# Paired expert-weight loads: two streaming slots filled by one DMA, with a matching feature order in the token gather

A Trainium2 kernel in raw Bass, reviewed for correctness before it was run.

## The reference

~~~python
import jax, jax.numpy as jnp
from jax import lax
import numpy as np
D_MODEL = 1024
BATCH = 1
SEQ = 256
DEPTH = 2
D_MIX = D_MODEL
D_POOL = D_MIX // 2
POOL_WINDOWS = (2, 4, 8, 16)
N_POOL_GROUPS = len(POOL_WINDOWS)
POOL_GROUP_DIM = D_POOL // N_POOL_GROUPS
D_ATTN = D_MIX - D_POOL
NA_HEAD_DIM = 32
NA_HEADS = D_ATTN // NA_HEAD_DIM
D_IN = D_POOL + 3 * D_ATTN
GRID_W = 64
NA_KH_MAX = 8
NA_KW = 16
D_FF = 4 * D_MODEL
N_EXPERTS = 8
TOP_K = 2
D_FF_EXPERT = (7 * D_MODEL) // 2
MOE_BLOCK = 256
RMS_EPS = 1e-6
N_DENSE = (DEPTH + 1) // 2
N_MOE = DEPTH // 2
kernel_name = 'hybrid_pool_natten_moe_encoder'
def rmsnorm(x, g):
    xf = x.astype(jnp.float32)
    y = xf * lax.rsqrt(jnp.mean(xf * xf, axis=-1, keepdims=True) + RMS_EPS)
    return (y * g.astype(jnp.float32)).astype(x.dtype)
def pool_mixer(u, pool_w, pool_scale):
    S = u.shape[1]
    uf = u.astype(jnp.float32)
    cs = jnp.concatenate([jnp.zeros_like(uf[:, :1]), jnp.cumsum(uf, axis=1)], axis=1)
    t = np.arange(S)
    outs = []
    for g, w in enumerate(POOL_WINDOWS):
        c_lo, c_hi = g * POOL_GROUP_DIM, (g + 1) * POOL_GROUP_DIM
        lo = np.clip(t - w // 2, 0, S)
        hi = np.clip(t + w - w // 2, 0, S)
        csg = cs[:, :, c_lo:c_hi]
        win_mean = (csg[:, hi] - csg[:, lo]) / (hi - lo).astype(np.float32)[None, :, None]
        delta = (win_mean - uf[:, :, c_lo:c_hi]).astype(u.dtype)
        outs.append(jnp.einsum('bsc,cd->bsd', delta, pool_w[g]))
    return jnp.concatenate(outs, axis=-1) * pool_scale
def neighbourhood_attention(q, k, v, rpb):
    B, S = q.shape[0], q.shape[1]
    rows = S // GRID_W
    kh = min(NA_KH_MAX, rows)
    qg = (q * (NA_HEAD_DIM ** -0.5)).reshape(B, rows, GRID_W, NA_HEADS, NA_HEAD_DIM)
    kg = k.reshape(B, rows, GRID_W, NA_HEADS, NA_HEAD_DIM)
    vg = v.reshape(B, rows, GRID_W, NA_HEADS, NA_HEAD_DIM)
    cols = np.arange(GRID_W)
    c0 = np.clip(cols - NA_KW // 2, 0, GRID_W - NA_KW)
    col_idx = c0[:, None] + np.arange(NA_KW)[None, :]
    dc = col_idx - cols[:, None] + (NA_KW - 1)
    def one_row(r):
        r0 = jnp.clip(r - kh // 2, 0, rows - kh)
        k_rows = lax.dynamic_slice_in_dim(kg, r0, kh, axis=1)
        v_rows = lax.dynamic_slice_in_dim(vg, r0, kh, axis=1)
        k_nb = k_rows[:, :, col_idx]
        v_nb = v_rows[:, :, col_idx]
        q_row = lax.dynamic_index_in_dim(qg, r, axis=1, keepdims=False)
        s = jnp.einsum('bchd,bicjhd->bhcij', q_row, k_nb, preferred_element_type=jnp.float32)
        dr = r0 + jnp.arange(kh) - r + (NA_KH_MAX - 1)
        bias = rpb[:, dr[:, None, None], dc[None, :, :]]
        s = s + jnp.transpose(bias, (0, 2, 1, 3)).astype(jnp.float32)[None]
        p = jax.nn.softmax(s.reshape(B, NA_HEADS, GRID_W, kh * NA_KW), axis=-1)
        p = p.reshape(B, NA_HEADS, GRID_W, kh, NA_KW).astype(v.dtype)
        return jnp.einsum('bhcij,bicjhd->bchd', p, v_nb)
    out = lax.map(one_row, jnp.arange(rows))
    return jnp.transpose(out, (1, 0, 2, 3, 4)).reshape(B, S, D_ATTN)
def swiglu(x, wg, wu, wd):
    a = jnp.einsum('bsd,df->bsf', x, wg)
    b = jnp.einsum('bsd,df->bsf', x, wu)
    return jnp.einsum('bsf,fd->bsd', jax.nn.silu(a) * b, wd)
def moe_swiglu(h, w_router, w_gate, w_up, w_down):
    B, S, D = h.shape
    T = B * S
    xt = h.reshape(T, D)
    logits = jnp.einsum('td,de->te', xt, w_router, preferred_element_type=jnp.float32)
    top_logit, top_idx = lax.top_k(logits, TOP_K)
    gates = jax.nn.softmax(top_logit, axis=-1)
    A = T * TOP_K
    e_flat = top_idx.reshape(A)
    g_flat = gates.reshape(A)
    tok_flat = jnp.repeat(jnp.arange(T, dtype=jnp.int32), TOP_K)
    order = jnp.argsort(e_flat)
    e_sorted = e_flat[order]
    counts = jnp.bincount(e_flat, length=N_EXPERTS)
    padded = (counts + MOE_BLOCK - 1) // MOE_BLOCK * MOE_BLOCK
    start = jnp.cumsum(counts) - counts
    pad_end = jnp.cumsum(padded)
    pad_start = pad_end - padded
    dest = pad_start[e_sorted] + (jnp.arange(A) - start[e_sorted])
    n_blocks = (A + MOE_BLOCK - 1) // MOE_BLOCK + N_EXPERTS
    n_rows = n_blocks * MOE_BLOCK
    row_tok = jnp.zeros((n_rows,), jnp.int32).at[dest].set(tok_flat[order])
    row_gate = jnp.zeros((n_rows,), jnp.float32).at[dest].set(g_flat[order])
    block_expert = jnp.minimum(
        jnp.searchsorted(pad_end, jnp.arange(n_blocks) * MOE_BLOCK, side='right'), N_EXPERTS - 1)
    def run_block(args):
        tok, gate, e = args
        xb = xt[tok]
        a = xb @ w_gate[e]
        b = xb @ w_up[e]
        y = (jax.nn.silu(a) * b) @ w_down[e]
        return y * gate[:, None].astype(y.dtype)
    ys = lax.map(run_block, (row_tok.reshape(n_blocks, MOE_BLOCK),
                             row_gate.reshape(n_blocks, MOE_BLOCK), block_expert))
    out = jnp.zeros((T, D), h.dtype).at[row_tok].add(ys.reshape(n_rows, D).astype(h.dtype))
    return out.reshape(B, S, D)
def setup_inputs(seed: int = 0) -> dict:
    key = jax.random.key(seed)
    ks = jax.random.split(key, 17)
    f32 = jnp.float32
    def nrm(k, shape, scale):
        return jax.random.normal(k, shape, f32) * scale
    def gain(k, shape):
        return 1.0 + 0.05 * jax.random.normal(k, shape, f32)
    return {
        'x': nrm(ks[0], (BATCH, SEQ, D_MODEL), 1.0),
        'mix_norm_pre': gain(ks[1], (DEPTH, D_MODEL)),
        'mix_norm_post': gain(ks[2], (DEPTH, D_MODEL)),
        'ffn_norm_pre': gain(ks[3], (DEPTH, D_MODEL)),
        'ffn_norm_post': gain(ks[4], (DEPTH, D_MODEL)),
        'w_in': nrm(ks[5], (DEPTH, D_MODEL, D_IN), D_MODEL ** -0.5),
        'pool_w': nrm(ks[6], (DEPTH, N_POOL_GROUPS, POOL_GROUP_DIM, POOL_GROUP_DIM), POOL_GROUP_DIM ** -0.5),
        'pool_scale': gain(ks[7], (DEPTH, D_POOL)),
        'na_rpb': nrm(ks[8], (DEPTH, NA_HEADS, 2 * NA_KH_MAX - 1, 2 * NA_KW - 1), 0.1),
        'w_out': nrm(ks[9], (DEPTH, D_MIX, D_MODEL), D_MIX ** -0.5),
        'dense_w_gate': nrm(ks[10], (N_DENSE, D_MODEL, D_FF), D_MODEL ** -0.5),
        'dense_w_up': nrm(ks[11], (N_DENSE, D_MODEL, D_FF), D_MODEL ** -0.5),
        'dense_w_down': nrm(ks[12], (N_DENSE, D_FF, D_MODEL), D_FF ** -0.5),
        'moe_router': nrm(ks[13], (N_MOE, D_MODEL, N_EXPERTS), D_MODEL ** -0.5),
        'moe_w_gate': nrm(ks[14], (N_MOE, N_EXPERTS, D_MODEL, D_FF_EXPERT), D_MODEL ** -0.5),
        'moe_w_up': nrm(ks[15], (N_MOE, N_EXPERTS, D_MODEL, D_FF_EXPERT), D_MODEL ** -0.5),
        'moe_w_down': nrm(ks[16], (N_MOE, N_EXPERTS, D_FF_EXPERT, D_MODEL), D_FF_EXPERT ** -0.5),
    }
def reference(x, mix_norm_pre, mix_norm_post, ffn_norm_pre, ffn_norm_post, w_in, pool_w,
              pool_scale, na_rpb, w_out, dense_w_gate, dense_w_up, dense_w_down,
              moe_router, moe_w_gate, moe_w_up, moe_w_down):
    B, S, _ = x.shape
    h = x
    for layer in range(DEPTH):
        hn = rmsnorm(h, mix_norm_pre[layer])
        proj = jnp.einsum('bsd,de->bse', hn, w_in[layer])
        u = proj[..., :D_POOL]
        q = proj[..., D_POOL:D_POOL + D_ATTN].reshape(B, S, NA_HEADS, NA_HEAD_DIM)
        k = proj[..., D_POOL + D_ATTN:D_POOL + 2 * D_ATTN].reshape(B, S, NA_HEADS, NA_HEAD_DIM)
        v = proj[..., D_POOL + 2 * D_ATTN:].reshape(B, S, NA_HEADS, NA_HEAD_DIM)
        y_pool = pool_mixer(u, pool_w[layer], pool_scale[layer])
        y_na = neighbourhood_attention(q, k, v, na_rpb[layer])
        mix = jnp.einsum('bse,ed->bsd', jnp.concatenate([y_pool, y_na], axis=-1), w_out[layer])
        h = h + rmsnorm(mix, mix_norm_post[layer])
        hn = rmsnorm(h, ffn_norm_pre[layer])
        j = layer // 2
        if layer % 2 == 0:
            f = swiglu(hn, dense_w_gate[j], dense_w_up[j], dense_w_down[j])
        else:
            f = moe_swiglu(hn, moe_router[j], moe_w_gate[j], moe_w_up[j], moe_w_down[j])
        h = h + rmsnorm(f, ffn_norm_post[layer])
    return h
_drawn_inputs = setup_inputs
def setup_inputs(seed=0):
    import zlib
    import numpy as np
    out = dict(_drawn_inputs(seed))
    spreads = {}
    factors = {}
    for name, (base, spread) in spreads.items():
        noise = np.random.default_rng([zlib.crc32(name.encode()), seed]).standard_normal(out[name].shape)
        drawn = base * np.exp(spread * noise) if base else spread * noise
        out[name] = __import__('jax').numpy.asarray(drawn.astype(out[name].dtype))
    for name, factor in factors.items():
        out[name] = (out[name] * factor).astype(out[name].dtype)
    return out
~~~

## The kernel before

This version passed the check below.

Parts that the change does not touch are left out, as marked.

~~~python
from contextlib import ExitStack
import concourse.bass as bass
from concourse import mybir
from concourse.alu_op_type import AluOpType as ALU
ACT = mybir.ActivationFunctionType
AX = mybir.AxisListType
F32 = mybir.dt.float32
F32R = mybir.dt.float32r
I32 = mybir.dt.int32
P = 128
D = 1024
DT = D // P
S = 256
NT = S // P
DEPTH = 2
C4 = 512
C2 = 256
HEADS = 16
HD = 32
ROWS, COLS = 4, 64
QC = 32
WIN = 40
WIN0 = 24
KWIN = 16
RPB_H, RPB_R = 15 * 31, 31
SEEN = 3 * RPB_R + (WIN - 1) + 8 + 1
WORDS = -(-4 * 4 * SEEN // 32) * 32
RW = 3 * RPB_H + SEEN
MASKED = -1e30
EPS = 1e-6
POOL_PAD = 8
FE = 3584
DBLOCKS = 4096 // C4
NE = 8
CAP = 96
PAIR = 64
ITEM_CAP = (CAP, PAIR, CAP, CAP, PAIR, CAP, CAP, PAIR)
ITEM_RANK = (0, 5, 1, 2, 6, 3, 4, 7)
EXTRA = 5
ITEMS = NE + EXTRA
FH = FE // 2
FJ = FH // 4
DJ = D // 4
FT = FH // P
Q = 32
TG = CAP // Q
GROUPS = 8
RING = 3
STAGE = 3
MIX_LOADS = 6
DENSE_LOADS = 3 * DBLOCKS
MOE0 = 2 * MIX_LOADS + DENSE_LOADS
assert 2 * MOE0 % STAGE == 0
UNIT = FE
SLOTS = 12
H_SLOT = 10
EXTRA_SLOTS = 8
def ffn_order(blocks):
    order = [("gate", 0), ("up", 0)]
    for b in range(1, blocks):
        order += [("gate", b), ("down", b - 1), ("up", b)]
    return order + [("down", blocks - 1)]
DENSE = ffn_order(DBLOCKS)
FILL_ENGINE = (0, 1, 0, 0, 0, 1, 0, 1)
FILLS = (FILL_ENGINE.count(0), FILL_ENGINE.count(1))
UNITS = 3 * DT
EXTRA_TURNS = UNITS // EXTRA_SLOTS
HALF_UNITS = DT // 2
BANKS = 2 * TG
PARTS = BANKS - 1
N_UNITS = NE * UNITS
SLOT_OF = [n % SLOTS for n in range(N_UNITS - 2)] + [SLOTS - 1, 0]
assert N_UNITS % SLOTS == 0 and H_SLOT not in SLOT_OF[N_UNITS - SLOTS + H_SLOT:]
LOADS = [SLOT_OF[:n].count(SLOT_OF[n]) + 1 for n in range(N_UNITS)]
TAKEN = [max([m for m in range(n) if SLOT_OF[m] == SLOT_OF[n]], default=-1) for n in range(N_UNITS)]
assert UNITS % EXTRA_SLOTS == 0 and HALF_UNITS * UNIT == FT * D
K_ID, K_TRI, K_ONE = 0, P, 2 * P
K_IOTA = 3 * P
K_MASK = K_IOTA + P
K_EDGE = K_MASK + 2 * WIN
K_LT = K_EDGE + 64
K_KEY = K_LT + 64
K_RANK = K_KEY + NE
K_EID = K_RANK + NE
K_CAP = K_EID + NE
K_ZERO = K_CAP + NE
K_EPS = K_ZERO + 2
K_SUM = K_EPS + 1
K_ALL = K_SUM + NE
def mixing_first_load(layer):
    return layer * (MIX_LOADS + DENSE_LOADS)
def hybrid_encoder(nc, x, mix_pre, mix_post, ffn_pre, ffn_post, w_in, pool_w, pool_scale, rpb,
                   w_out, d_gate, d_up, d_down, router, e_gate, e_up, e_down, consts, out):
    with ExitStack() as ctx:
        def sem(name):
            return ctx.enter_context(nc.semaphore(name))
        plan_top = [-(-nc.sbuf_base // 32) * 32]
        def sb(name, shape, dt=F32, over=None, skip=0):
            size = 4
            for n in shape[1:]:
                size *= n
            if over is None:
                at = plan_top[0]
                plan_top[0] += -(-size // 32) * 32
            else:
                at = addr[over] + skip
            addr[name] = at
            return nc.alloc_sbuf_tensor_at(name, shape, dt, offset=at)
        addr = {}
        bias = sb("bias", [P, HEADS * 2 * ROWS * WIN])
        qT = sb("qT", [P, 4, S])
        kT = sb("kT", [P, 4, S])
# ... lines 113 to 124 left out
        cols = sb("cols", [P, 8])
        assert addr["bias"] + 4 * UNIT * H_SLOT <= addr["h"] and addr["win_b"] <= addr["bias"] + 4 * UNIT * (H_SLOT + 1)
        sb("spare", [P, (addr["bias"] + 4 * UNIT * SLOTS - plan_top[0]) // 4])
        hs = sb("hs", [P, NT, D])
        hT_hi = sb("hT_hi", [P, DT, S], F32R)
        hT_lo = sb("hT_lo", [P, DT, S], F32R)
# ... lines 131 to 146 left out
        assert plan_top[0] <= nc.sbuf_usable_end
        prob_b = sb("prob_b", [P, 2, 4, ROWS, COLS], over="spare")
        assert addr["prob_b"] + 4 * 8 * ROWS * COLS <= addr["hs"]
        pt01 = sb("pt01", [P, 2, D], over="hs")
        assert max(4 * RW, 3 * WORDS) <= 4 * 2 * D
        rwords = [sb("rwords_a", [P, RW], over="pt23"), sb("rwords_b", [P, RW], over="ypT_lo")]
        words0 = [sb(f"words0_{k}", [P, 4 * SEEN], over="pt23", skip=WORDS * k) for k in range(3)]
        words0.append(sb("words0_3", [P, 4 * SEEN], over="ypT_lo"))
        junk = sb("junk", [P, NT, D], over="hT_lo")
        win_c = [sb(f"win_c{k}", [P, S + 2 * POOL_PAD], over=t) for k, t in enumerate(("qT", "prob"))]
        win_d = [sb(f"win_d{k}", [P, S + 2 * POOL_PAD], over=t, skip=2048) for k, t in enumerate(("qT", "prob"))]
        hT_full = sb("hT_full", [P, DT, S], over="hT_hi")
        lgT = sb("lgT", [P, S], over="poolw", skip=4 * (DT * CAP + TG * DJ))
        ypT_hi = sb("ypT_hi", [P, 4, S], F32R, over="hT_hi")
        yaT_hi = sb("yaT_hi", [P, 4, S], F32R, over="hT_lo")
        yaT_lo = sb("yaT_lo", [P, 4, S], F32R, over="hT_lo", skip=4 * 4 * S)
        dhid_hi = sb("dhid_hi", [P, 4, S], F32R, over="qT")
        dhid_lo = sb("dhid_lo", [P, 4, S], F32R, over="kT")
        dsilu = sb("dsilu", [P, 2, C4], over="vv")
        facc = sb("facc", [P, NT, D], over="prob")
        hid = sb("hid", [P, 2, TG, FJ], over="hT_hi")
        e = hid[:, :, :, :].rearrange("p h s (t r) -> p h s t r", r=Q)
        hidp = sb("hidp", [P, 2, FT, Q], over="hT_hi", skip=4 * 2 * TG * FJ)
        xT = sb("xT", [P, TG, DT, Q], over="poolw")
        y = sb("y", [P, TG, DJ], over="poolw", skip=4 * DT * CAP)
        pickw = sb("pickw", [P, NT, TG * P], over="poolw", skip=4 * (DT * CAP + TG * DJ))
        pick = sb("pick", [P, NT, CAP], over="poolw", skip=4 * (DT * CAP + TG * DJ + NT * TG * P))
        spread = sb("spread", [P, NT, TG, P], over="gpre")
        units = [sb(f"unit{k}", [P, UNIT], over="bias", skip=4 * UNIT * k) for k in range(SLOTS)]
        ident = cst[:, K_ID:K_ID + P]
        tri = cst[:, K_TRI:K_TRI + P]
        ones = cst[:, K_ONE:K_ONE + P]
        iota = cst[:, K_IOTA:K_IOTA + P]
        key_off = cst[:, K_KEY:K_KEY + NE]
        item_rank = cst[:, K_RANK:K_RANK + NE]
        numbers = cst[:, K_EID:K_EID + NE]
        caps = cst[:, K_CAP:K_CAP + NE]
        quad_sum = cst[:, K_SUM:K_SUM + NE]
        mask = cst[:, K_MASK:K_MASK + 2 * WIN].rearrange("p (b j) -> p b j", b=2)
        edge = cst[:, K_EDGE:K_EDGE + 64].rearrange("p (g s e) -> p g s e", g=4, s=2)
        before = cst[:, K_LT:K_LT + 64].rearrange("p (e f) -> p e f", e=NE)
        biasv = bias[:, :].rearrange("p (h b i j) -> p h b i j", h=HEADS, b=2, i=ROWS)
        def query_order(ap):
            v = ap.rearrange("p (r b c) -> p r b c", b=2, r=ROWS)
            a = [list(d) for d in v.ap]
            return bass.AP(v.tensor, v.offset + QC - 1, a[:-1] + [[-1, QC]])
        def token_order(ap):
            v = ap.rearrange("p (n c) -> p n c", c=QC)
            a = [list(d) for d in v.ap]
            return bass.AP(v.tensor, v.offset + QC - 1, a[:-1] + [[-1, QC]])
# ... lines 197 to 223 left out
        psum = ctx.enter_context(nc.psum_tensor("psum", [P, 8 * C4], F32))
        pa, pb, pc, pd = (psum[:, 2 * C4 * n:2 * C4 * (n + 1)] for n in range(4))
        half_landed = [sem(f"half_landed{i}") for i in range(2)]
        w_landed = [sem(f"w_landed{i}") for i in range(RING)]
        unit_landed = [sem(f"unit_landed{i}") for i in range(SLOTS)]
        unit_done = sem("unit_done")
        hi_ready = sem("hi_ready")
        first_hi = sem("first_hi")
# ... lines 232 to 317 left out
        def wait_fill(eng, layer, f):
            n = FILL_ENGINE[f]
            eng.wait_ge((fill_act, fill_dve)[n], FILLS[n] * layer + FILL_ENGINE[:f + 1].count(n))
        def word_buffer(layer, quarter):
            return rwords[quarter % 2] if layer else words0[quarter]
        def load_rwords(eng, layer, quarter):
# ... lines 324 to 327 left out
            for r in range(ROWS):
                at = first - RPB_R * r - (QC - 1)
                dst = word_buffer(layer, quarter)[QC * r:QC * (r + 1), :]
                if layer:
                    src = bass.AP(rpb.tensor, at, [[1, QC], [1, RW]])
                else:
                    src = bass.AP(rpb.tensor, at, [[1, QC], [RPB_H, 4], [1, SEEN]])
                    dst = dst.rearrange("p (h n) -> p h n", h=4)
                eng.dma_start(dst, src).then_inc(rwords_landed[layer][quarter], 16)
        def window_delta(eng, link, layer, g, bufs):
            w = 2 << g
            src, n = uT[:, g, :], S + 2 * POOL_PAD
            for k in range(g + 1):
# ... lines 341 to 343 left out
                src = dst
            at = POOL_PAD - w // 2
            mean = src[:, at:at + S]
            link(eng.tensor_scalar(mean, mean, 1.0 / w, None, ALU.mult))
            ends = bass.AP(src, mean.offset, [list(mean.ap[0]), [S - 8, 2], [1, 8]])
            link(eng.tensor_tensor(ends, ends, edge[:, g], ALU.mult))
            return eng.tensor_tensor(delta[:, g, :], mean, uT[:, g, POOL_PAD:POOL_PAD + S], ALU.subtract)
        MH = 2 * MOE0
        def quad(j):
            return slice(Q * j, Q * (j + 1))
        def bank(half, s):
            return (pa, pb, pc)[s][:, half * C4:half * C4 + FJ]
        def ready_count(i, half, s, groups):
            return i * BANKS + (half * TG + (TG if s == groups - 1 else s + 1))
        def bank_step(s, groups):
            return TG - s if s == groups - 1 else 1
        def bank_count(half, s, groups):
            return half * TG + s + 1 if groups == TG else (1, 3, 5)[2 * half + s]
        def count_step(half, s, groups):
            return 1 if groups == TG or half == s == 0 else 2
        def unit_slot(i, u):
            return SLOT_OF[i * UNITS + u] if isinstance(i, int) else u % EXTRA_SLOTS
        def unit_loads(i, u):
            if isinstance(i, int):
                return LOADS[i * UNITS + u]
            return (i - NE) * EXTRA_TURNS + (SLOT_OF.count(u % EXTRA_SLOTS) + u // EXTRA_SLOTS + 1)
        def ends(i):
            return i * 2 - 6
        gather_out = (pa[:, 0:DJ], pa[:, C4:C4 + DJ], pa[:, DJ:2 * DJ])
        down_out = (pd[:, 0:DJ], pd[:, C4:C4 + DJ], pd[:, DJ:2 * DJ])
        comb_out = (pb[:, 0:C4], pb[:, C4:2 * C4], pc[:, 0:C4], pc[:, C4:2 * C4])
        last_out = (pc[:, 0:C4], pc[:, C4:2 * C4], pd[:, 0:C4], pd[:, C4:2 * C4])
        end_out = ((pa[:, 0:DJ], pa[:, C4:C4 + DJ], pb[:, 0:DJ], pb[:, C4:C4 + DJ]),
                   (pc[:, 0:DJ], pc[:, C4:C4 + DJ], pd[:, 0:DJ], pd[:, C4:C4 + DJ]))
        def by_bank(ap):
            return ap.rearrange("p (b n) -> p b n", b=4)
        total = [psum[:, 4 * C4 * t:4 * C4 * (t + 1)].rearrange("p (b n) -> p b n", b=4)[:, :, 0:DJ] for t in range(NT)]
        block = ctx.enter_context(nc.Block())
        @block.sync
        def _(sp):
            sp.dma_start(h[:, :, :], x[0].rearrange("(t p) n -> p t n", p=P)).then_inc(x_landed, 16)
            sp.dma_start(gpre[:, :], mix_pre[0].partition_broadcast(P)).then_inc(gpre0_landed, 16)
            sp.dma_start(ident, consts[:, K_ID:K_ID + P]).then_inc(ident_landed, 16)
            def load(seq, src, tiles):
                if seq >= RING:
                    sp.wait_ge(split_ready, 2 * (seq - RING) + 2)
                dst = ring[:, seq % RING, :].rearrange("p (t n) -> p t n", t=tiles)
# ... lines 391 to 399 left out
                    load_rwords(sp, 0, 1)
                if seq == 2:
                    load_rwords(sp, 0, 2)
                    load_rwords(sp, 0, 3)
            def by_tile(w):
                return w.rearrange("(t p) n -> p t n", p=P)
            for layer in range(DEPTH):
                s0 = mixing_first_load(layer)
                wi, wo = by_tile(w_in[layer]), by_tile(w_out[layer])
                for j, c in enumerate((1, 2, 3, 0)):
                    load(s0 + j, wi[:, :, c * C4:(c + 1) * C4], DT)
                load(s0 + 4, wo[:, 4:8, :], 4)
                load(s0 + 5, wo[:, 0:4, :], 4)
                if layer == 0:
                    for j, (what, b) in enumerate(DENSE):
                        cut = slice(b * C4, (b + 1) * C4)
                        if what == "down":
                            load(MIX_LOADS + j, by_tile(d_down[0, cut]), 4)
                        else:
                            w = d_gate if what == "gate" else d_up
                            load(MIX_LOADS + j, by_tile(w[0])[:, :, cut], DT)
            def load_unit(i, expert, u):
                part, v = u // DT, u % DT
                if part == 2:
                    src = e_down[0, expert].rearrange("e (h p t) n -> p (e h) (t n)", h=2, p=P)
                    at = v % HALF_UNITS * UNIT
                    src = src[:, v // HALF_UNITS, at:at + UNIT]
                else:
                    src = (e_gate, e_up)[part][0, expert].rearrange("e (t p) n -> p (e t) n", p=P)[:, v, :]
                slot = unit_slot(i, u)
                sp.dma_start(units[slot][:, :], src).then_inc(unit_landed[slot], 16)
            zeroth = slice(0, 1)
            sp.wait_ge(scored, GROUPS * DEPTH - 1)
            load_unit(0, zeroth, 0)
            sp.wait_ge(scored, GROUPS * DEPTH)
            load_unit(0, zeroth, 1)
            sp.wait_ge(pv_done, GROUPS * DEPTH)
            sp.wait_ge(delta_ready, 3 * DEPTH)
            for u in range(2, 5):
                sp.wait_ge(split_ready, 2 * (MOE0 - 4 + u))
                load_unit(0, zeroth, u)
            for u in range(5, 9):
                sp.wait_ge(half_done, MH - max(7 - u, 0))
                load_unit(0, zeroth, u)
            sp.wait_ge(rms_post, 2 * 3)
            load_unit(0, zeroth, 9)
            sp.wait_ge(h_parked, 16 * NT)
            sp.wait_ge(hs_ready, 2 * 4)
            load_unit(0, zeroth, 10)
            sp.wait_ge(logits_done, 1)
            load_unit(0, zeroth, 11)
            for u in range(SLOTS, UNITS):
                sp.wait_ge(unit_done, TAKEN[u] + 1)
                load_unit(0, zeroth, u)
            sp.wait_ge(order_ready, 1)
            for i in range(1, NE):
                expert = bass.ds(sp.value_load(order[0:1, i:i + 1], min_val=0, max_val=NE - 1), 1)
                for u in range(UNITS):
                    sp.wait_ge(unit_done, TAKEN[i * UNITS + u] + 1)
                    load_unit(i, expert, u)
            sp.wait_ge(unit_done, max(n for n in range(N_UNITS) if SLOT_OF[n] == H_SLOT) + 1)
            sp.dma_start(h[:, :, :], out[0].rearrange("(t p) n -> p t n", p=P)).then_inc(h_back, 16)
            sp.dma_start(gpost[:, :], ffn_post[1].partition_broadcast(P)).then_inc(gpost_back, 16)
            sp.wait_ge(plan_ready, 1)
            extra = sp.value_load(plan[0:1, 7:8], min_val=0, max_val=EXTRA)
            with sp.Fori(0, EXTRA) as n:
                with sp.If(n < extra):
                    expert = bass.ds(sp.value_load(plan[0:1, bass.ds(n, 1)], min_val=0, max_val=NE - 1), 1)
                    for u in range(UNITS):
                        sp.wait_ge(unit_done, (n + NE) * UNITS + max(u - EXTRA_SLOTS + 1, 0))
                        load_unit(n + NE, expert, u)
            for t in range(NT):
                sp.wait_ge(h_ready, 2 * 3 + t + 1)
                sp.dma_start(out[0, t * P:(t + 1) * P, :], h[:, t, :]).then_inc(out_landed, 16)
            sp.wait_ge(out_landed, 16 * NT)
        @block.gpsimd
        def _(pool):
            steps = [0]
            def link(ins):
                steps[0] += 1
                ins.then_inc(pool_step, 1)
# ... lines 481 to 490 left out
            def build_bias(layer):
                for quarter in range(4):
                    pool.wait_ge(rwords_landed[layer][quarter], 64)
                    for b in range(2):
                        at = word_buffer(layer, quarter)[:, 8 - 8 * b:]
                        words = bass.AP(at.tensor, at.offset,
                                        [list(at.ap[0]), [RPB_H if layer else SEEN, 4], [RPB_R, ROWS], [1, WIN]])
                        m = mask[:, b, :].unsqueeze(1).unsqueeze(1).broadcast_to([P, 4, ROWS, WIN])
                        first = 8 * (quarter // 2) + quarter % 2
# ... lines 500 to 509 left out
            def plan_items():
# ... lines 511 to 533 left out
                def compare(dst, a, b, op):
                    link(pool.tensor_tensor(dst, a, b, ALU.subtract))
                    link(pool.tensor_scalar(dst, dst, 0.0, None, op))
                pool.wait_ge(slots_ready, 1)
                link(pool.tensor_scalar(key, cnt, float(NE), None, ALU.mult))
                link(pool.tensor_tensor(key, key, key_off, ALU.add))
                compare(big, by_expert(key), key.unsqueeze(2).broadcast_to([P, NE, NE]), ALU.is_gt)
# ... lines 541 to 552 left out
                compare(extras, item_count, caps, ALU.is_gt)
                link(pool.tensor_scalar(tmp8, item_count, -float(CAP), None, ALU.add))
                compare(tmp8, tmp8, caps, ALU.is_gt)
                link(pool.tensor_tensor(extras, extras, tmp8, ALU.add))
                link(pool.tensor_scalar(tmp, item_slot, 0.5, None, ALU.add))
                compare(te(rho), te(tmp), per_item(caps), ALU.is_gt)
                link(pool.tensor_scalar(tmp, tmp, -float(CAP), None, ALU.add))
                compare(te(tmp), te(tmp), per_item(caps), ALU.is_gt)
                link(pool.tensor_tensor(rho, rho, tmp, ALU.add))
# ... lines 562 to 567 left out
                link(pool.tensor_tensor(te(item), te(rho), per_item(base), ALU.add))
                link(pool.tensor_scalar(tmp, rho, 0.5, None, ALU.is_gt))
                link(pool.tensor_tensor(item, item, tmp, ALU.mult))
                own = f(320, 16)
                for n in range(EXTRA):
                    for src, dst in ((slots, item_pos), (item_gates, item_gate)):
                        link(pool.tensor_scalar(own, item, float(n + 1), None, ALU.is_equal))
                        link(pool.tensor_tensor(own, own, src, ALU.mult))
                        sum_last(dst[:, :, NE + n:NE + n + 1], te(own), NE)
                    link(pool.tensor_scalar(tmp8, inc, n + 0.5, None, ALU.is_lt))
                    sum_last(row[:, n:n + 1], tmp8, NE)
                link(pool.tensor_scalar(item_pos[:, :, NE:ITEMS], item_pos[:, :, NE:ITEMS], -1.0, None, ALU.add))
                if EXTRA < 7:
                    link(pool.memset(row[:, EXTRA:7], 0.0))
                link(pool.tensor_scalar(row[:, 0:7], row[:, 0:7], float(NE - 1), None, ALU.min))
                for n in range(EXTRA):
                    compare(tmp8, numbers, row[:, n:n + 1].broadcast_to([P, NE]), ALU.is_equal)
# ... lines 585 to 623 left out
        def _(pe):
# ... lines 625 to 670 left out
            def mixing(layer):
# ... lines 672 to 767 left out
                for f in range(4):
                    if f == 0:
                        open_half(2 * layer, (pc[:, 0:C2], pc[:, C2:C4]), h0)
                        continue
                    fill(f, 0)
                    if f == 3:
# ... lines 774 to 802 left out
            def dense():
# ... lines 804 to 824 left out
                for j, (what, b) in enumerate(DENSE):
                    if what == "down" and b == DBLOCKS - 1:
                        last_down(j, b)
                        continue
                    for c in range(2):
                        if what == "down":
# ... lines 831 to 835 left out
                        else:
# ... lines 837 to 840 left out
                            if (j, c) == (0, 0):
                                open_half(1, (bank[:, 0:S], bank[:, S:2 * S]), h0)
                                continue
                            for f in range(2):
                                for dt in range(DT):
# ... lines 846 to 862 left out
                ins.then_inc(logits_tp, 1)
                keep_busy(pc, ident, cst[:, 0:S], 2)
                pe.wait_ge(sel0_ready, 1)
                sel0 = rt[:, 70:72]
                mm(pa[:, C4:C4 + 2], tri, sel0, start=True, stop=False, skip_group_check=True)
                mm(pa[:, C4 + 1:C4 + 2], ones, sel0[:, 0:1], start=False, stop=True, skip_group_check=True).then_inc(
                    count0_done, 1)
                keep_busy(pc, ident, cst[:, 0:S], 2)
                gather(0, TG)
                pe.wait_ge(sel_ready, 1)
                sel = rt[:, 16:32].rearrange("p (t e) -> p t e", t=NT)
                mm(pb[:, C4:C4 + NE], tri, sel[:, 0], start=True, stop=True)
                mm(pb[:, C4 + NE:C4 + 2 * NE], ones, sel[:, 0], start=True, stop=False)
                mm(pb[:, C4 + NE:C4 + 2 * NE], tri, sel[:, 1], start=False, stop=True)
                mm(pb[:, C4 + 2 * NE:C4 + 3 * NE], ones, sel[:, 0], start=True, stop=False)
                mm(pb[:, C4 + 2 * NE:C4 + 3 * NE], ones, sel[:, 1], start=False, stop=True).then_inc(count_done, 1)
            def gather(i, groups):
                pe.wait_ge(pick_ready, i + 1)
                for s in range(groups):
                    for t in range(NT):
                        for j in range(4):
                            blocks = hs[:, t, :].rearrange("p (b j a) -> p b j a", j=4, a=Q)[:, :, j, :]
                            ins = mm(gather_out[s][quad(j)], pick[:, t, Q * s:Q * (s + 1)], blocks,
                                     start=t == 0, stop=t == NT - 1)
                ins.then_inc(gather_done, 1)
            def combine(i, groups, outs):
                pe.wait_ge(y_act, i + 1)
                pe.wait_ge(spread_ready, i + 1)
                for t in range(NT):
                    for s in range(groups):
                        for j in range(4):
                            ins = mm(outs[j][:, t * DJ:(t + 1) * DJ], spread[quad(j), t, s, :], y[quad(j), s, :],
                                     start=s == 0, stop=s == groups - 1)
                ins.then_inc(comb_done, 1)
            def combine_end(i, groups):
                pe.wait_ge(y_act, i + 1)
                pe.wait_ge(spread_ready, i + 1)
                for t in range(NT):
                    if t:
                        for j in range(2, 4):
                            mm(end_out[t][j], ident, facc[:, t, j * DJ:(j + 1) * DJ], start=True, stop=False,
                               skip_group_check=True)
                    for s in range(groups):
                        for j in range(4):
                            ins = mm(end_out[t][j], spread[quad(j), t, s, :], y[quad(j), s, :],
                                     start=False, stop=s == groups - 1, skip_group_check=True)
                    ins.then_inc(comb_done, 1)
            def sum_so_far(i):
                pe.wait_ge(facc_done, ends(i))
                for t in range(NT):
                    for j in range(4 - 2 * t):
                        mm(end_out[t][j], ident, facc[:, t, j * DJ:(j + 1) * DJ], start=True, stop=False,
                           skip_group_check=True)
            def turn_picks(i, groups, bank):
                pe.wait_ge(pickw_ready, i + 1)
                for t in range(NT):
                    for s in range(groups):
                        ins = pe.transpose(bank[:, t * C4 + s * P:t * C4 + (s + 1) * P], pickw[:, t, s * P:(s + 1) * P],
                                           ident)
                ins.then_inc(spread_tp, 1)
            def expert_item(i, groups, before, after, first=False, last=False, extra=False):
                def landed(u):
                    pe.wait_ge(unit_landed[unit_slot(i, u)], unit_loads(i, u) * 16)
                def project_tokens(dt, u, half, s):
                    w = units[unit_slot(i, u)]
                    for j in range(4):
                        at = half * FH + j * FJ
                        ins = mm(bank(half, s)[quad(j)], xT[:, s, dt, :], w[:, at:at + FJ],
                                 start=dt == 0, stop=dt == DT - 1)
                    return ins
                def project_hidden(half, u, tiles, s):
                    for t in tiles:
                        for j in range(4):
                            at = t * D + j * DJ
                            w = units[unit_slot(i, u + at // UNIT)][:, at % UNIT:at % UNIT + DJ]
                            ins = mm(down_out[s][quad(j)], e[:, half, s, t, :], w, start=half == t == 0 and s != 2,
                                     stop=half == 1 and t == FT - 1, skip_group_check=s == 2)
                    return ins
                if not first:
                    pe.wait_ge(facc_done, ends(i) if extra else i)
                if extra:
                    gather(i, groups)
                pe.wait_ge(x_ready, i + 1)
                for dt in range(DT):
                    landed(dt)
                    for half in range(2):
                        for s in range(groups):
# ... lines 950 to 952 left out
                            if dt == DT - 1 and (half, s) != (1, groups - 1):
                                ins.then_inc(gate_done, count_step(half, s, groups))
                    ins.then_inc(unit_done, 1)
                    if last and dt == 1:
                        combine(i - 1, before, last_out)
# ... lines 958 to 960 left out
                for dt in range(DT):
                    u = DT + dt
                    landed(u)
                    for half in range(2):
                        for s in range(groups):
# ... lines 966 to 968 left out
                            if dt == DT - 1 and (half, s) != (1, groups - 1):
                                ins.then_inc(up_done, count_step(half, s, groups))
                    ins.then_inc(unit_done, 1)
                if not first:
                    pe.wait_ge(y_act, i)
                for v in range(0, DT, 2):
                    half, u = v // HALF_UNITS, 2 * DT + v
                    h0 = 2 * DT + half * HALF_UNITS
                    row = 7 * (v % HALF_UNITS) // 2
                    landed(u)
                    for s in range(groups):
                        if v % HALF_UNITS == 0:
                            pe.wait_ge(e_ready, ready_count(i, half, s, groups))
                        project_hidden(half, h0, range(row, row + 3), s)
                    if v == HALF_UNITS:
                        if not (first or last or extra):
                            combine(i - 1, before, comb_out)
# ... lines 986 to 991 left out
                    for s in range(groups):
                        ins = project_hidden(half, h0, range(row + 3, row + 4), s)
                    ins.then_inc(unit_done, 1)
                    if v == HALF_UNITS and not (last or extra):
                        pe.wait_ge(spread_ready, i + 1)
                        gather(i + 1, after)
                    for s in range(groups):
                        ins = project_hidden(half, h0, range(row + 4, row + 7), s)
                    ins.then_inc(unit_done, 1)
                if last or extra:
                    combine_end(i, groups)
# ... lines 1003 to 1013 left out
            for i in range(NE):
                g = [ITEM_CAP[n] // Q for n in (max(i - 1, 0), i)] + [ITEM_CAP[i + 1] // Q if i + 1 < NE else TG]
                expert_item(i, g[1], g[0], g[2], first=i == 0, last=i == NE - 1)
            extra = pe.value_load(plan[0:1, 7:8], min_val=0, max_val=EXTRA)
# ... lines 1018 to 1021 left out
        def _(act):
# ... lines 1023 to 1036 left out
            def root(s):
                return act.activation(s, s, ACT.Sqrt, scale=1.0 / D, bias=st[:, 40:41])
            def rms(dst, src, c):
                counts["squares"] += 1
# ... lines 1041 to 1044 left out
            def first_norm():
                act.wait_ge(x_landed, 16)
                for t in range(NT):
                    counts["squares"] += 1
                    act.activation(hs[:, t, :], h[:, t, :], ACT.Square, accum_out=st[:, t:t + 1]).then_inc(squares, 1)
                    act.wait_ge(squares, counts["squares"])
                    if t == 0:
# ... lines 1052 to 1070 left out
            def root_of_sums(c):
                act.wait_ge(squares, counts["squares"])
                return act.activation(st[:, c:c + 1], st[:, c:c + 1], ACT.Sqrt, scale=1.0 / D,
                                      bias=st[:, 16 + c:17 + c])
            def norm_pair(n, value):
                act.preload_act_table(ACT.Sqrt)
# ... lines 1077 to 1192 left out
            def expert_item(i, groups, first=False, last=False, extra=False):
                if last:
                    spread_in(i, groups, pc, i)
                for half in range(2):
                    for s in range(groups):
                        if (half, s) == (1, groups - 1):
                            act.wait_ge(unit_done, i * UNITS + DT)
                        else:
                            act.wait_ge(gate_done, i * PARTS + bank_count(half, s, groups))
                        act.activation(hid[:, half, s, :], bank(half, s), ACT.Silu).then_inc(
                            silu_done, bank_step(s, groups))
                if not last:
                    spread_in(i, groups, pa, None if first else ends(i) - 1 if extra else i)
                act.wait_ge(unit_done, i * UNITS + UNITS)
                both = pd[:, :].rearrange("p (b n) -> p b n", b=2)[:, :, 0:DJ]
                ins = act.activation(y[:, 0:2, :], both, ACT.Copy)
# ... lines 1209 to 1232 left out
        def _(dve):
# ... lines 1234 to 1304 left out
            def norm_pair(n, value):
                dve.wait_ge(gpost_landed, 16 * (n + 1))
                dve.wait_ge(gpre_landed, 16 * (n + 1))
                for t in range(NT):
# ... lines 1309 to 1326 left out
                    else:
                        dve.wait_ge(bank_done, 3 * n + 3)
                        dve.tensor_tensor(hs[:, 1, 0:C4], pb[:, 0:C4], gpost[:, 0:C4], ALU.mult).then_inc(
                            bank_gained, 1)
                    dve.wait_ge(rms_pre, 2 * (n + 1) + t + 1)
# ... lines 1332 to 1339 left out
            def last_norm(value):
                dve.wait_ge(gpost_back, 16)
                dve.wait_ge(h_back, 16)
                for t in range(NT):
                    dve.wait_ge(comb_done, value + t)
                    dve.tensor_tensor(by_bank(hs[:, t, :]), total[t], by_bank(gpost[:, :]), ALU.mult).then_inc(
                        gained, 1)
                for t in range(NT):
# ... lines 1348 to 1436 left out
            def routing():
# ... lines 1438 to 1453 left out
                link(dve.tensor_reduce(rank0, te(above), AX.X, ALU.add))
                dve.tensor_scalar(sel0, rank0, 1.5, None, ALU.is_lt).then_inc(sel0_ready, 1)
                other = te(lg).unsqueeze(2).broadcast_to([P, NT, NE, NE])
                own = te(lg).unsqueeze(3).broadcast_to([P, NT, NE, NE])
# ... lines 1458 to 1473 left out
                link(dve.tensor_reduce(m1, te(lg), AX.X, ALU.max))
                dve.tensor_scalar(sel, rank, 1.5, None, ALU.is_lt).then_inc(sel_ready, 1)
                dve.tensor_tensor(te(sh), te(lg), m1.unsqueeze(2).broadcast_to([P, NT, NE]),
                                  ALU.subtract).then_inc(lshift_ready, 1)
# ... lines 1478 to 1524 left out
            def hidden(i, half, s, groups):
# ... lines 1526 to 1531 left out
                if (half, s) == (1, groups - 1):
                    dve.wait_ge(unit_done, i * UNITS + 2 * DT)
                else:
                    dve.wait_ge(up_done, i * PARTS + bank_count(half, s, groups))
# ... lines 1536 to 1589 left out
_INS = ['x', 'mix_norm_pre', 'mix_norm_post', 'ffn_norm_pre', 'ffn_norm_post', 'w_in', 'pool_w', 'pool_scale',
# ... lines 1591 to 1620 left out
def kernel(**inputs):
# ... lines 1622 to 1626 left out
    for name in _INS:
        a = np.ascontiguousarray(inputs[name])
        arrays[f"in_{name}"] = a
        args.append(nc.dram_tensor(f"in_{name}", a.shape, mybir.dt.from_np(a.dtype), kind="ExternalInput").ap())
    consts = shape_constants()
    arrays["in_consts"] = consts
    args.append(nc.dram_tensor("in_consts", consts.shape, F32, kind="ExternalInput").ap())
    args.append(nc.dram_tensor("out", (1, S, D), F32, kind="ExternalOutput").ap())
# ... lines 1635 to 1638 left out
~~~

## The change

The change halves the number of weight DMAs for experts 1 to 7. Two neighbouring units go into two adjacent slots with one transfer that signals one semaphore; the last eight units, expert 0 and the extra items still load singly. So that a gate or up pair is one contiguous run per partition, input features are laid out as `(b p w)` instead of `(t p)`, and the gather picks columns of `hs` in the same order. The load counts, wait values and extra-item offsets are derived from the new signal table.

~~~diff
--- before.py
+++ after.py
@@ -70,9 +70,12 @@
 PARTS = BANKS - 1
 N_UNITS = NE * UNITS
 SLOT_OF = [n % SLOTS for n in range(N_UNITS - 2)] + [SLOTS - 1, 0]
 assert N_UNITS % SLOTS == 0 and H_SLOT not in SLOT_OF[N_UNITS - SLOTS + H_SLOT:]
-LOADS = [SLOT_OF[:n].count(SLOT_OF[n]) + 1 for n in range(N_UNITS)]
+PAIRED = range(UNITS, N_UNITS - DT)
+FIRST_OF = [n - n % 2 if n in PAIRED else n for n in range(N_UNITS)]
+SIGNALS = [SLOT_OF[n] if FIRST_OF[n] == n else None for n in range(N_UNITS)]
+LOADS = [SIGNALS[:FIRST_OF[n]].count(SLOT_OF[FIRST_OF[n]]) + 1 for n in range(N_UNITS)]
 TAKEN = [max([m for m in range(n) if SLOT_OF[m] == SLOT_OF[n]], default=-1) for n in range(N_UNITS)]
 assert UNITS % EXTRA_SLOTS == 0 and HALF_UNITS * UNIT == FT * D
 K_ID, K_TRI, K_ONE = 0, P, 2 * P
 K_IOTA = 3 * P
@@ -171,8 +174,9 @@
         y = sb("y", [P, TG, DJ], over="poolw", skip=4 * DT * CAP)
         pickw = sb("pickw", [P, NT, TG * P], over="poolw", skip=4 * (DT * CAP + TG * DJ))
         pick = sb("pick", [P, NT, CAP], over="poolw", skip=4 * (DT * CAP + TG * DJ + NT * TG * P))
         spread = sb("spread", [P, NT, TG, P], over="gpre")
+        slots_all = sb("slots_all", [P, SLOTS * UNIT], over="bias")
         units = [sb(f"unit{k}", [P, UNIT], over="bias", skip=4 * UNIT * k) for k in range(SLOTS)]
         ident = cst[:, K_ID:K_ID + P]
         tri = cst[:, K_TRI:K_TRI + P]
         ones = cst[:, K_ONE:K_ONE + P]
@@ -362,12 +366,14 @@
         def count_step(half, s, groups):
             return 1 if groups == TG or half == s == 0 else 2
         def unit_slot(i, u):
             return SLOT_OF[i * UNITS + u] if isinstance(i, int) else u % EXTRA_SLOTS
+        def signal_slot(i, u):
+            return SLOT_OF[FIRST_OF[i * UNITS + u]] if isinstance(i, int) else u % EXTRA_SLOTS
         def unit_loads(i, u):
             if isinstance(i, int):
                 return LOADS[i * UNITS + u]
-            return (i - NE) * EXTRA_TURNS + (SLOT_OF.count(u % EXTRA_SLOTS) + u // EXTRA_SLOTS + 1)
+            return (i - NE) * EXTRA_TURNS + (SIGNALS.count(u % EXTRA_SLOTS) + u // EXTRA_SLOTS + 1)
         def ends(i):
             return i * 2 - 6
         gather_out = (pa[:, 0:DJ], pa[:, C4:C4 + DJ], pa[:, DJ:2 * DJ])
         down_out = (pd[:, 0:DJ], pd[:, C4:C4 + DJ], pd[:, DJ:2 * DJ])
@@ -417,18 +423,19 @@
                             load(MIX_LOADS + j, by_tile(d_down[0, cut]), 4)
                         else:
                             w = d_gate if what == "gate" else d_up
                             load(MIX_LOADS + j, by_tile(w[0])[:, :, cut], DT)
-            def load_unit(i, expert, u):
+            def load_unit(i, expert, u, n=1):
                 part, v = u // DT, u % DT
                 if part == 2:
                     src = e_down[0, expert].rearrange("e (h p t) n -> p (e h) (t n)", h=2, p=P)
                     at = v % HALF_UNITS * UNIT
-                    src = src[:, v // HALF_UNITS, at:at + UNIT]
+                    src = src[:, v // HALF_UNITS, at:at + n * UNIT]
                 else:
-                    src = (e_gate, e_up)[part][0, expert].rearrange("e (t p) n -> p (e t) n", p=P)[:, v, :]
+                    src = (e_gate, e_up)[part][0, expert].rearrange("e (b p w) n -> p (e b) (w n)", p=P, w=2)
+                    src = src[:, v // 2, v % 2 * FE:(v % 2 + n) * FE]
                 slot = unit_slot(i, u)
-                sp.dma_start(units[slot][:, :], src).then_inc(unit_landed[slot], 16)
+                sp.dma_start(slots_all[:, slot * UNIT:(slot + n) * UNIT], src).then_inc(unit_landed[slot], 16)
             zeroth = slice(0, 1)
             sp.wait_ge(scored, GROUPS * DEPTH - 1)
             load_unit(0, zeroth, 0)
             sp.wait_ge(scored, GROUPS * DEPTH)
@@ -454,10 +461,14 @@
             sp.wait_ge(order_ready, 1)
             for i in range(1, NE):
                 expert = bass.ds(sp.value_load(order[0:1, i:i + 1], min_val=0, max_val=NE - 1), 1)
                 for u in range(UNITS):
-                    sp.wait_ge(unit_done, TAKEN[i * UNITS + u] + 1)
-                    load_unit(i, expert, u)
+                    n = i * UNITS + u
+                    if FIRST_OF[n] < n:
+                        continue
+                    count = FIRST_OF[n:n + 2].count(n)
+                    sp.wait_ge(unit_done, max(TAKEN[n:n + count]) + 1)
+                    load_unit(i, expert, u, count)
             sp.wait_ge(unit_done, max(n for n in range(N_UNITS) if SLOT_OF[n] == H_SLOT) + 1)
             sp.dma_start(h[:, :, :], out[0].rearrange("(t p) n -> p t n", p=P)).then_inc(h_back, 16)
             sp.dma_start(gpost[:, :], ffn_post[1].partition_broadcast(P)).then_inc(gpost_back, 16)
             sp.wait_ge(plan_ready, 1)
@@ -880,9 +891,9 @@
                 pe.wait_ge(pick_ready, i + 1)
                 for s in range(groups):
                     for t in range(NT):
                         for j in range(4):
-                            blocks = hs[:, t, :].rearrange("p (b j a) -> p b j a", j=4, a=Q)[:, :, j, :]
+                            blocks = hs[:, t, :].rearrange("p (b j a w) -> p b w j a", j=4, a=Q, w=2)[:, :, :, j, :]
                             ins = mm(gather_out[s][quad(j)], pick[:, t, Q * s:Q * (s + 1)], blocks,
                                      start=t == 0, stop=t == NT - 1)
                 ins.then_inc(gather_done, 1)
             def combine(i, groups, outs):
@@ -921,9 +932,9 @@
                                            ident)
                 ins.then_inc(spread_tp, 1)
             def expert_item(i, groups, before, after, first=False, last=False, extra=False):
                 def landed(u):
-                    pe.wait_ge(unit_landed[unit_slot(i, u)], unit_loads(i, u) * 16)
+                    pe.wait_ge(unit_landed[signal_slot(i, u)], unit_loads(i, u) * 16)
                 def project_tokens(dt, u, half, s):
                     w = units[unit_slot(i, u)]
                     for j in range(4):
                         at = half * FH + j * FJ
~~~

## The check

The check is the build for the chip, then a run in the instruction-level simulator with its race detector on. The run must end, and the outputs must be finite and agree with the reference within bounds. The ways it can end:

A. it passes
B. a data race: two accesses to the same memory (SBUF, PSUM or DRAM) that nothing orders, a PSUM bank conflict among them
C. a semaphore race: a wait that different increments can meet, or an increment or clear that is not ordered with a wait and can change what the wait sees
D. deadlock or hang: instructions wait on each other for ever, whether the build finds the cycle, the simulator stops, or the run times out
E. NaN or inf turns up in an output or on the way
F. wrong values: finite, but they differ from the reference by more than the check allows
G. a read of memory that was never written or still holds another tile's data, or an access out of bounds
H. the build refuses the kernel: no space, an operand or instruction that the hardware rules do not allow, or a check of the builder such as low-precision accumulation
I. the chip stops the program with an error

## The review, before the run

**Feature order (wrong values).**
- Unit `dt = 2b + w` now holds feature `256b + 2p + w` on partition p, from `"e (b p w) n -> p (e b) (w n)"`.
- The gather view `"p (b j a w) -> p b w j a"` with j=4, a=32, w=2 gives b=4. Column `(2b + w)*32 + a` of quadrant j holds feature `256b + 2(32j + a) + w`.
- The 32x32 turns then put that feature on partition `32j + a` of `xT[:, s, dt, :]`, the same feature as the weights.
- Gate and up share the branch. Single loads use `v % 2 * FE`, so expert 0 and the extra items use the same order. Router and down paths do not depend on it.

**Source and destination ranges.**
- UNITS = 24 and DT = 8 are even, so a pair starts at even u and never crosses a part or a half.
- For down, `at` is 0 or 2 units and `at + 2 * UNIT` reaches at most 4*3584 = 14*1024, the end of the row.
- `PAIRED` is 24..183, where `SLOT_OF[n] = n % 12`. Each pair is (even, even+1), at most (10, 11). The moved slots, 190 in 11 and 191 in 0, are outside it.
- `slots_all` sits at `bias` with exactly the bytes of the twelve `units`.
- A row is 28,672 bytes over 128 partitions, one long run, far below the descriptor-count limit in the Trainium skill page "DMA: Bandwidth & Descriptors".

**Increments against waits.**
- A pair raises only its even slot. `landed` waits on `signal_slot` with `LOADS` counted from the same table.
- Slot 4 is signalled by 4, 16, ..., 172, then 184: the wait for 172 and 173 is 15*16, for 184 it is 16*16.
- Slot 5 is signalled by 5, 17, 185, so unit 185 waits for 48. Slot 11 is signalled by 11, 23, 190.
- Slot 0 gets 17 signals, the last from 191. `SIGNALS.count` gives the extras 17 for slot 0, 2 for slot 1 and 3 for slot 5, matching the DMAs issued.

**Slot reuse.**
- A pair waits for `max(TAKEN[n:n + count]) + 1`. For (24, 25) that is 14, so units 12 and 13 are both consumed.
- The down row that spans two units is read before the second unit's `unit_done`.
- `h` returns into slot 10 after `unit_done` reaches 179. Unit 178 was read only after the whole pair landed, so that DMA cannot still be writing.

**Progress.** Pair n needs units through n-11, all loaded earlier in SP order. PE reaches them without needing n. The skipped odd iterations are covered by `count`, which is 1 from 184 on, including the slice at 191.

**Least trusted place: the pair-to-single handover.**
- Load 184 may start after unit 172 alone. It raises `unit_landed[4]` from 240 towards 256 while PE still has to execute unit 173's wait for 240.
- PE already passed 240 for unit 172. Load 184 follows that through `unit_done`, so its increments cannot stand in for the pair's.
- Slot 5 is not overwritten until unit 173 is done. The same holds for 186, 188 and 191.

**Operand form.** The moving operand now has three free dims, `[128, 4, 2, 32]`, 256 elements against a `[32, 256]` output. The old one was `[128, 8, 32]` against the same output, so differing shapes of equal count are accepted. The partition still comes from dim 0 alone, as the skill page "SBUF — State Buffer" requires. The step of two fp32 elements costs at most speed.

**Numerics.** Only the grouping of the contraction over features changes, which is fp32 rounding. Routing is untouched. No new memory is read before it is written, since each pair fills both slots before its one signal completes.

Chances: A 88, B 2, C 4, D 1, E 0.5, F 2, G 0.5, H 2, I 0.
Forecast: A

## The result

The version read memory that it had not written, or went out of bounds.

~~~text
RuntimeError: Attempt to read data for sbuf tensor unit0_115 (id: 72) accessed memory that's potentially conflicting with
  - slots_all_114 (line 111, 
~~~

## The repair

A later version passed the same check. Against the failing version:

~~~diff
--- before.py
+++ after.py
@@ -170,19 +170,19 @@
         hid = sb("hid", [P, 2, TG, FJ], over="hT_hi")
         e = hid[:, :, :, :].rearrange("p h s (t r) -> p h s t r", r=Q)
         hidp = sb("hidp", [P, 2, FT, Q], over="hT_hi", skip=4 * 2 * TG * FJ)
         xT = sb("xT", [P, TG, DT, Q], over="poolw")
         y = sb("y", [P, TG, DJ], over="poolw", skip=4 * DT * CAP)
         pickw = sb("pickw", [P, NT, TG * P], over="poolw", skip=4 * (DT * CAP + TG * DJ))
         pick = sb("pick", [P, NT, CAP], over="poolw", skip=4 * (DT * CAP + TG * DJ + NT * TG * P))
         spread = sb("spread", [P, NT, TG, P], over="gpre")
         slots_all = sb("slots_all", [P, SLOTS * UNIT], over="bias")
-        units = [sb(f"unit{k}", [P, UNIT], over="bias", skip=4 * UNIT * k) for k in range(SLOTS)]
+        units = [slots_all[:, k * UNIT:(k + 1) * UNIT] for k in range(SLOTS)]
         ident = cst[:, K_ID:K_ID + P]
         tri = cst[:, K_TRI:K_TRI + P]
         ones = cst[:, K_ONE:K_ONE + P]
         iota = cst[:, K_IOTA:K_IOTA + P]
         key_off = cst[:, K_KEY:K_KEY + NE]
         item_rank = cst[:, K_RANK:K_RANK + NE]
         numbers = cst[:, K_EID:K_EID + NE]
         caps = cst[:, K_CAP:K_CAP + NE]
         quad_sum = cst[:, K_SUM:K_SUM + NE]
~~~

## Why

**The fault.** The change writes the weight slots through one SBUF tensor and reads them through others at the same addresses. The new line `slots_all = sb("slots_all", [P, SLOTS * UNIT], over="bias")` allocates a tensor over the whole slot area. The next line still allocates twelve more tensors there: `units = [sb(f"unit{k}", [P, UNIT], over="bias", skip=4 * UNIT * k) for k in range(SLOTS)]`.

The load moved to the new tensor: `sp.dma_start(slots_all[:, slot * UNIT:(slot + n) * UNIT], src)`. The reads did not. `project_tokens` still takes `w = units[unit_slot(i, u)]`, and `project_hidden` still slices `units[unit_slot(i, u + at // UNIT)]`. In the old code writer and reader both went through `units[slot]`.

**How the message arises.**
1. `load_unit(0, zeroth, 0)` writes slot 0 with `n=1`. It goes through `slots_all`, as every unit load now does, so the simulator counts those bytes as belonging to that tensor.
2. PE passes `landed(0)`, which waits correctly for 16 on slot 0.
3. In item 0, `dt` 0, the first `project_tokens` reads `units[0]`.
4. The bytes belong to another tensor, so the read is refused: "Attempt to read data for sbuf tensor unit0_115" with `slots_all_114` as the conflicting tensor.

The first read of slot 0 in code order is this one, on a single load for expert 0. Pairing, the signal tables and the skipped odd iterations play no part in it. The suffixes 114 and 115 fit the two neighbouring allocation lines. Line 111 fits `return nc.alloc_sbuf_tensor_at(...)`: it stands at 108 before the change, and the change adds three lines above it.

Overlap alone is not what is refused. The kernel before also laid `unit0` over `bias` and passed. There `load_unit` wrote each unit's bytes through the same unit tensor that PE then read.

**The repair.** One line changes: `units = [slots_all[:, k * UNIT:(k + 1) * UNIT] for k in range(SLOTS)]`. Each unit becomes a slice of the tensor that the DMA writes, so reader and writer name the same tensor. Every other line of the repair's hunk is context.

Slot k starts at `4 * UNIT * k` bytes past `bias` in both forms, so operands and addresses are the same. The repair therefore changes what the checker sees, not which bytes move. It is still the proper form: reads and writes of the slots are now tracked on one tensor, and the later version passed with the race detector on. That pass also covers the feature order, the load counts and the four-dimensional moving operand, none of which the repair touches.

**Not settled.** The message is cut within its first entry, so further conflicting tensors may have been listed. The wording "potentially conflicting" does not state the exact ownership rule. That the last writer owns the bytes is inferred from the earlier pass, this failure and the repair. Reverting only the load to `units[slot]` for single loads would still leave the pairs writing across two unit tensors; that variant is not run.

## On a chip

Probably no harm on a chip: only the checker objects. The Trainium skill page "SBUF — State Buffer" describes an operand as a start address with steps and counts, so the tensor's name does not reach the hardware, and the addresses are equal before and after the repair. No chip run is shown.

## The review in hindsight

The review missed the fault, at the step "`slots_all` sits at `bias` with exactly the bytes of the twelve `units`." It had both tensors in view and took equal bytes as proof that a write through one serves a read through the other. It did not ask which tensor the simulator would count as owner of those bytes.

The same assumption returns in "No new memory is read before it is written, since each pair fills both slots before its one signal completes." That argues about bytes and semaphores only, and G received 0.5.

The diff itself showed it. `sp.dma_start(units[slot][:, :], src)` is removed in favour of `slots_all[...]`, while `w = units[unit_slot(i, u)]` stays as context and the `units` allocation is kept beside the new one. A simulator that refuses a read of bytes still held by another tensor must stop at the first weight read.

The "least trusted place" was the pair-to-single handover, which the first failing read never reaches. The work on feature order, signal counts, slot reuse and the operand's shape stands: the repaired version passed without touching any of them.

## What to carry to other kernels

When a change adds a second tensor over memory that is already allocated, list for each buffer which handle writes it and which handle reads it, not only which bytes. This simulator refused a read through one tensor of bytes last written through another, although addresses and semaphores were right. Allocate one tensor and take the parts as slices of it. In the kernel before, the overlaid unit tensors passed: each was written through its own handle before being read.
